# A change to a kernel

A Trainium2 kernel in Tile. Each change is traced through the code before it is run; then its result is given, and at the end why.

## The inputs

From the reference program:

~~~python
D_MODEL = 1024
BATCH = 1
SEQ = 1024
DEPTH = 2
N_MIXERS = 2
HG_HEADS = 8
HG_DK = D_MODEL // HG_HEADS
HG_DV = D_MODEL // HG_HEADS
HG_KDIM = HG_HEADS * HG_DK
HG_VDIM = HG_HEADS * HG_DV
HG_CHUNK = 64
N_HGRN = (DEPTH + 1) // 2
LRU_WIDTH = D_MODEL
LRU_BLOCKS = 4
LRU_BW = LRU_WIDTH // LRU_BLOCKS
CONV_WIDTH = 4
LRU_C = 8.0
N_LRU = DEPTH // 2
D_FF = ((8 * D_MODEL // 3 + 255) // 256) * 256
EPS = 1e-6
kernel_name = "hgrn2_rglru_interleaved_trunk"
_drawn_inputs = setup_inputs
def setup_inputs(seed: int = 0) -> dict:
    key = jax.random.key(seed)
    ks = jax.random.split(key, 24)
    f32 = jnp.float32
    D = D_MODEL
    def nrm(k, shape, fan_in):
        return jax.random.normal(k, shape, f32) * (fan_in ** -0.5)
    x = jax.random.normal(ks[0], (BATCH, SEQ, D), f32)
    norm_mix = 1.0 + 0.02 * jax.random.normal(ks[1], (DEPTH, D), f32)
    norm_ffn = 1.0 + 0.02 * jax.random.normal(ks[2], (DEPTH, D), f32)
    norm_final = 1.0 + 0.02 * jax.random.normal(ks[3], (D,), f32)
    hgrn_w_in = nrm(ks[4], (N_HGRN, D, 2 * HG_KDIM + 2 * HG_VDIM), D)
    hgrn_lb = 0.1 * jax.random.normal(ks[5], (N_HGRN + 1, HG_KDIM), f32)
    hgrn_norm = 1.0 + 0.02 * jax.random.normal(ks[6], (N_HGRN, HG_DV), f32)
    hgrn_w_out = nrm(ks[7], (N_HGRN, HG_VDIM, D), HG_VDIM)
    lru_w_in = nrm(ks[8], (N_LRU, D, 2 * LRU_WIDTH), D)
    lru_conv_w = nrm(ks[9], (N_LRU, CONV_WIDTH, LRU_WIDTH), CONV_WIDTH)
    lru_conv_b = 0.01 * jax.random.normal(ks[10], (N_LRU, LRU_WIDTH), f32)
    lru_wa = nrm(ks[11], (N_LRU, LRU_BLOCKS, LRU_BW, LRU_BW), LRU_BW)
    lru_ba = 0.01 * jax.random.normal(ks[12], (N_LRU, LRU_WIDTH), f32)
    lru_wx = nrm(ks[13], (N_LRU, LRU_BLOCKS, LRU_BW, LRU_BW), LRU_BW)
    lru_bx = 0.01 * jax.random.normal(ks[14], (N_LRU, LRU_WIDTH), f32)
    a0 = jax.random.uniform(ks[15], (N_LRU, LRU_WIDTH), f32, 0.9, 0.999)
    s = a0 ** (1.0 / LRU_C)
    lru_lambda = jnp.log(s) - jnp.log1p(-s)
    lru_w_out = nrm(ks[16], (N_LRU, LRU_WIDTH, D), LRU_WIDTH)
    ffn_w_in = nrm(ks[17], (DEPTH, D, 2 * D_FF), D)
    ffn_w_out = nrm(ks[18], (DEPTH, D_FF, D), D_FF)
    return {"x": x, "norm_mix": norm_mix, "norm_ffn": norm_ffn, "norm_final": norm_final,
            "hgrn_w_in": hgrn_w_in, "hgrn_lb": hgrn_lb, "hgrn_norm": hgrn_norm, "hgrn_w_out": hgrn_w_out,
            "lru_w_in": lru_w_in, "lru_conv_w": lru_conv_w, "lru_conv_b": lru_conv_b,
            "lru_wa": lru_wa, "lru_ba": lru_ba, "lru_wx": lru_wx, "lru_bx": lru_bx,
            "lru_lambda": lru_lambda, "lru_w_out": lru_w_out,
            "ffn_w_in": ffn_w_in, "ffn_w_out": ffn_w_out}
def setup_inputs(seed=0):
    import zlib
    import numpy as np
    out = dict(_drawn_inputs(seed))
    spreads = {}
    factors = {'norm_ffn': 2.933,
     'norm_final': 27.164,
     'hgrn_lb': 6.736,
     'hgrn_norm': 4.136,
     'lru_ba': 200.0,
     'lru_bx': 64.0,
     'lru_conv_b': 8.0,
     'lru_wa': 3.044}
    for name, (base, spread) in spreads.items():
        noise = np.random.default_rng([zlib.crc32(name.encode()), seed]).standard_normal(out[name].shape)
        drawn = base * np.exp(spread * noise) if base else spread * noise
        out[name] = __import__('jax').numpy.asarray(drawn.astype(out[name].dtype))
    for name, factor in factors.items():
        out[name] = (out[name] * factor).astype(out[name].dtype)
    return out
~~~

## The kernel

This version passes the check below.

~~~python
import math
from contextlib import ExitStack
import concourse.bass as bass
import concourse.tile as tile
from concourse import mybir
from concourse.masks import make_identity
from concourse._compat import with_exitstack
F32 = mybir.dt.float32
F32R = mybir.dt.float32r
I32 = mybir.dt.int32
U8 = mybir.dt.uint8
AF = mybir.ActivationFunctionType
ALU = mybir.AluOpType
P = 128
H = 512
EPS = 1e-6
GELU_C = 0.7978845608028654
N_ST, N_BC, N_OUT = 7000.0, 3000.0, 1500.0
G_LV, G_PK, G_PU, G_PO, LAG = 1300.0, 1000.0, 1500.0, 5500.0, 1000.0
@with_exitstack
def tile_trunk(
    ctx: ExitStack,
    tc: tile.TileContext,
    x: bass.AP,
    norm_mix: bass.AP,
    norm_ffn: bass.AP,
    norm_final: bass.AP,
    hgrn_w_in: bass.AP,
    hgrn_lb: bass.AP,
    hgrn_norm: bass.AP,
    hgrn_w_out: bass.AP,
    lru_w_in: bass.AP,
    lru_conv_w: bass.AP,
    lru_conv_b: bass.AP,
    lru_wa: bass.AP,
    lru_ba: bass.AP,
    lru_wx: bass.AP,
    lru_bx: bass.AP,
    lru_lambda: bass.AP,
    lru_w_out: bass.AP,
    ffn_w_in: bass.AP,
    ffn_w_out: bass.AP,
    out: bass.AP,
    stop: int = 99,
):
    nc = tc.nc
    _, S, D = x.shape
    KT = D // P
    NHALF = S // H
    CPH = H // P
    DFF = ffn_w_out.shape[1]
    NH = hgrn_w_in.shape[2] // (4 * P)
    NB = lru_wa.shape[1]
    cp = ctx.enter_context(tc.tile_pool(name="const", bufs=1))
    sp = ctx.enter_context(tc.tile_pool(name="work", bufs=2))
    ps = ctx.enter_context(tc.tile_pool(name="psum", bufs=8, space=bass.MemoryType.PSUM))
    dp = ctx.enter_context(tc.tile_pool(name="spill", bufs=1, space=bass.MemoryType.DRAM))
    keep = tc.keep_in_program_order
    fix = [True]
    def ordered(f):
        def g(*args, **kwargs):
            ins = f(*args, **kwargs)
            return keep(ins) if fix[0] else ins
        return g
    tt = ordered(nc.vector.tensor_tensor)
    ts = ordered(nc.vector.tensor_scalar)
    stt = ordered(nc.vector.scalar_tensor_tensor)
    vcopy = ordered(nc.vector.tensor_copy)
    act = ordered(nc.scalar.activation)
    dma = ordered(nc.sync.dma_start)
    mm = nc.tensor.matmul
    BUFS = {"slab": 57, "raw": 6, "whi": 6, "wlo": 6, "F": 1}
    def t2k(tag, name, dtype=F32):
        return sp.tile([P, H], dtype, tag=tag, name=name, bufs=BUFS.get(tag, 2))
    def slab(name, dtype=F32):
        return t2k("slab", name, dtype)
    def psb(name):
        return ps.tile([P, H], F32, tag="p", name=name, bufs=8)
    def pe(ins):
        return keep(ins)
    ident = cp.tile([P, P], F32, name="ident")
    make_identity(nc, ident[:])
    ones = cp.tile([P, P], F32, name="ones")
    nc.vector.memset(ones[:], 1.0)
    identi = cp.tile([P, P], U8, name="identi")
    nc.vector.tensor_copy(identi[:], ident[:])
    masks = {}
    for m in (1, 2, 4, 8, 16, 32):
        mf = t2k("D", f"mf{m}")[:, :P]
        nc.gpsimd.memset(mf, 0.0)
        v = mf.rearrange("p (b h m) -> p b h m", h=2, m=m)[:, :, 1, :]
        nc.gpsimd.memset(v, 1.0)
        nb = P // (2 * m)
        nc.gpsimd.affine_select(
            out=v, in_=v, pattern=[[-2 * m, nb], [0, m]], compare_op=ALU.is_ge, fill=0.0, base=0, channel_multiplier=1
        )
        nc.gpsimd.affine_select(
            out=v, in_=v, pattern=[[2 * m, nb], [0, m]], compare_op=ALU.is_ge, fill=0.0, base=m - 1, channel_multiplier=-1
        )
        mi = cp.tile([P, P], U8, name=f"mask{m}")
        nc.gpsimd.tensor_copy(mi[:], mf)
        masks[m] = mi
    xT = [cp.tile([P, S], F32, name=f"xT{d}") for d in range(KT)]
    def half_of(d, half):
        return xT[d][:, half * H : (half + 1) * H]
    ss0 = [cp.tile([P, CPH, 2], F32, name=f"ss0_{half}") for half in range(NHALF)]
    xr = {}
    def load_x(half):
        for j in range(D // H):
            for i in range(CPH):
                t0 = half * H + i * P
                xr[half, i, j] = slab(f"xr{half}_{i}_{j}")
                dma(xr[half, i, j][:], x[0, t0 : t0 + P, j * H : (j + 1) * H])
    def turn_x(half, ds, copy):
        for d in ds:
            pt = psb(f"ptx{half}_{d}")
            dj = (d * P) % H
            for i in range(CPH):
                pe(nc.tensor.transpose(pt[:, i * P : (i + 1) * P], xr[half, i, d * P // H][:, dj : dj + P], ident[:]))
            copy(half_of(d, half), pt[:])
    def square_x(half, i, j):
        junk = t2k("A", f"junk{half}_{i}_{j}")
        act(junk[:], xr[half, i, j][:], AF.Square, accum_out=ss0[half][:, i, j : j + 1])
    def factors_x(half):
        st = sp.tile([P, CPH], F32, tag="st0", name=f"st0_{half}")
        tt(st[:], ss0[half][:, :, 0], ss0[half][:, :, 1], ALU.add)
        return rsqrt(f"n0{half}", st[:], 1.0 / D, CPH)
    def split(name, src, tag="slab", lo_engine=None):
        hi = t2k({"slab": "slab", "w": "whi"}[tag], f"hi_{name}", F32R)
        lo = t2k({"slab": "slab", "w": "wlo"}[tag], f"lo_{name}", F32R)
        act(hi[:], src, AF.Copy)
        (lo_engine.tensor_tensor if lo_engine else tt)(lo[:], src, hi[:], ALU.subtract)
        return hi, lo
    def load(name, src):
        raw = t2k("raw", f"raw_{name}")
        w = raw[:]
        if len(src.shape) == 3:
            w = w.rearrange("p (k f) -> p k f", k=src.shape[1])
        dma(w, src)
        return raw[:]
    def w_cols(name, w, c0, tag="w", lo_engine=None):
        src = w[:, c0 : c0 + P].rearrange("(k p) f -> p k f", p=P)
        raws = [load(f"{name}_{j}", src[:, 4 * j : 4 * j + 4, :]) for j in range(KT // 4)]
        res = []
        for j, raw in enumerate(raws):
            hi, lo = split(f"{name}_{j}", raw, tag, lo_engine)
            res += [(hi[:, k * P : (k + 1) * P], lo[:, k * P : (k + 1) * P]) for k in range(4)]
        return res
    def w_row(name, w, r, lo_engine=None, tag="w"):
        raws = [load(f"{name}_{j}", w[r : r + P, j * H : (j + 1) * H]) for j in range(D // H)]
        res = []
        for j, raw in enumerate(raws):
            hi, lo = split(f"{name}_{j}", raw, tag, lo_engine)
            res += [(hi[:, k * P : (k + 1) * P], lo[:, k * P : (k + 1) * P]) for k in range(4)]
        return res
    clock = [0.0]
    jobs, cores = [], []
    def step(c):
        try:
            c[1] = clock[0] + next(c[0])
        except StopIteration:
            (cores if c in cores else jobs).remove(c)
    def tick(ns):
        clock[0] += ns
        for c in jobs[:]:
            if c[1] <= clock[0]:
                step(c)
        for c in cores[:2]:
            if c[1] <= clock[0] and (c is cores[0] or cores[0][2]["tail"]):
                step(c)
    def start(gen):
        c = [gen, clock[0]]
        jobs.append(c)
        return c
    def finish(c):
        while c in jobs:
            step(c)
    def gemm(pt, ops, first=True, last=True, skip=False, ns=648):
        n = len(ops)
        for i, ((wh, wl), (xh, xl)) in enumerate(ops):
            st = (first and i == 0, last and i == n - 1)
            pe(mm(pt, wh, xh, start=st[0], stop=False, skip_group_check=skip))
            pe(mm(pt, wh, xl, start=False, stop=False, skip_group_check=skip))
            pe(mm(pt, wl, xh, start=False, stop=st[1], skip_group_check=skip))
            tick(ns)
    def rsqrt(name, src, scale, n):
        m = sp.tile([P, n], F32, tag="rs_m", name=f"rm_{name}")
        ts(m[:], src, scale, EPS, ALU.mult, ALU.add)
        yi = sp.tile([P, n], I32, tag="rs_i", name=f"ri_{name}")
        ts(yi[:], m[:].bitcast(I32), -0.5, 1597463007.0, ALU.mult, ALU.add)
        y = yi[:].bitcast(F32)
        for it in range(3):
            a = sp.tile([P, n], F32, tag="rs_a", name=f"ra_{name}_{it}")
            yn = sp.tile([P, n], F32, tag="rs_y", name=f"ry_{name}_{it}")
            tt(a[:], y, y, ALU.mult)
            stt(a[:], a[:], -0.5, m[:], ALU.mult, ALU.mult)
            stt(yn[:], a[:], 1.5, y, ALU.add, ALU.mult)
            y = yn[:]
        return y
    def norm_stats(name, half):
        acc = t2k("u", f"acc_{name}")
        act(acc[:], half_of(0, half), AF.Square)
        for d in range(1, KT):
            sq = t2k("A", f"sq_{name}_{d}")
            act(sq[:], half_of(d, half), AF.Square)
            tt(acc[:], acc[:], sq[:], ALU.add)
        yield N_ST
        st = psb(f"st_{name}")
        for i in range(CPH):
            pe(mm(st[:, i : i + 1], acc[:, i * P : (i + 1) * P], ones[:, 0:1], start=True, stop=True))
        return rsqrt(name, st[:, :CPH], 1.0 / D, CPH)
    def row_scale(name, rs):
        dg = sp.tile([P, CPH, P], F32, tag="slab", name=f"dg_{name}", bufs=BUFS["slab"])
        tt(
            dg[:],
            ident[:].unsqueeze(1).to_broadcast([P, CPH, P]),
            rs.unsqueeze(2).to_broadcast([P, CPH, P]),
            ALU.mult,
        )
        yield N_BC
        bc = psb(f"bc_{name}")
        for i in range(CPH):
            pe(mm(bc[:, i * P : (i + 1) * P], ones[:], dg[:, i, :], start=True, stop=True))
        return bc
    hn = {}
    def norm_half(name, wname, wi, half, rs=None):
        nm = f"{name}{half}"
        if rs is None:
            rs = yield from norm_stats(nm, half)
        bc = yield from row_scale(nm, rs)
        hn[half] = []
        for d in range(KT):
            h = slab(f"hf_{nm}_{d}")
            stt(h[:], half_of(d, half), pc(wname, wi * KT + d), bc[:], ALU.mult, ALU.mult)
            hi, lo = split(f"hn_{nm}_{d}", h[:], lo_engine=nc.gpsimd if d % 2 else None)
            hn[half].append((hi[:], lo[:]))
            yield 0.0
    sops = {}
    def norm_strassen(name, wname, wi, half):
        nm = f"{name}{half}"
        rs = yield from norm_stats(nm, half)
        bc = yield from row_scale(nm, rs)
        K2 = KT // 2
        def normed(d):
            h = slab(f"hs_{nm}_{d}")
            stt(h[:], half_of(d, half), pc(wname, wi * KT + d), bc[:], ALU.mult, ALU.mult)
            return h
        if half == 0:
            sops["f"] = []
            for d in range(KT):
                h = normed(d)
                sops["f"].append(h)
                key = "11" if d < K2 else "21"
                sops.setdefault(key, []).append(split(f"b_{nm}_{d}", h[:], lo_engine=nc.gpsimd if d % 2 else None))
            return
        b11, b21 = sops["f"][:K2], sops["f"][K2:]
        pool = nc.gpsimd.tensor_tensor
        def part(key, j, src, on_pool):
            sops.setdefault(key, []).append(split(f"{key}_{nm}_{j}", src[:], lo_engine=nc.gpsimd if on_pool else None))
        b12, t = [], []
        for j in range(K2):
            t.append(normed(K2 + j))
            part("22", j, t[j], False)
        for j in range(K2):
            b12.append(normed(j))
            tt(t[j][:], t[j][:], b12[j][:], ALU.subtract)
            part("t3", j, t[j], False)
        for j in range(K2):
            tt(t[j][:], t[j][:], b11[j][:], ALU.add)
            part("t2", j, t[j], False)
            pool(b11[j][:], b12[j][:], b11[j][:], ALU.subtract)
            pool(b21[j][:], t[j][:], b21[j][:], ALU.subtract)
        for j in range(K2):
            part("t1", j, b11[j], False)
        for j in range(K2):
            part("t4", j, b21[j], False)
    def hn_ops(ws, half):
        return list(zip(ws, hn[half]))
    def add_x(d, half, po):
        xs = half_of(d, half)
        tt(xs, xs, po[:], ALU.add)
    rates = []
    def lower_bounds():
        lbm, lb0, lb1, omlb = small("lbm"), small("lb0"), small("lb1"), small("omlb")
        tt(lbm[:], pcs("lb", 0, KT), pcs("lb", KT, KT), ALU.max)
        tt(lb0[:], pcs("lb", 0, KT), lbm[:], ALU.subtract)
        tt(lb1[:], pcs("lb", KT, KT), lbm[:], ALU.subtract)
        act(lb0[:], lb0[:], AF.Exp)
        act(lb1[:], lb1[:], AF.Exp)
        tt(lb0[:], lb0[:], lb1[:], ALU.add)
        nc.vector.reciprocal(lb0[:], lb0[:])
        tt(omlb[:], lb1[:], lb0[:], ALU.mult)
        return omlb
    def hgrn(norms, after):
        w_in, w_out = hgrn_w_in[0], hgrn_w_out[0]
        KD = NH * P
        omlb = lower_bounds()
        ats = [sp.tile([P, CPH, P], F32, tag="slab", name=f"at{i}", bufs=BUFS["slab"]) for i in range(2)]
        for a in ats:
            nc.gpsimd.memset(a[:], 0.0)
        n_at = [0]
        state = {}
        def core(h, half, hd, qt, ft, kt, gt, vt, sink, flags):
            nm = f"{h}_{half}"
            ct = lambda a, c: a[:, c * P : (c + 1) * P]
            at = ats[n_at[0] % 2]
            n_at[0] += 1
            lv = psb(f"lv0_{nm}")
            for c in range(CPH):
                pe(mm(ct(lv, c), ct(kt, c), ct(qt, c), start=True, stop=True))
            nc.vector.copy_predicated(
                at[:], identi[:].unsqueeze(1).to_broadcast([P, CPH, P]), lv[:].rearrange("p (c t) -> p c t", t=P)
            )
            qp = t2k("D", f"qp_{nm}")
            tt(qp[:], qt[:], ft[:], ALU.mult)
            yield G_LV
            Tt = t2k("F", f"T_{nm}")
            T, off, m = ft[:], 0, 1
            while m < P:
                lv = psb(f"lv{m}_{nm}")
                if m < 64:
                    second = lambda a: a.rearrange("p (b h m) -> p b h m", h=2, m=m)[:, :, 1, :]
                    lvc = lambda c: lv[:, c * 64 : (c + 1) * 64]
                    for c in range(CPH):
                        pe(
                            mm(
                                lvc(c).rearrange("p (b m) -> p b m", m=m),
                                ct(kt, c),
                                second(ct(qp, c)),
                                start=True,
                                stop=True,
                            )
                        )
                    sel = at[:].rearrange("p c (b h m) -> p c b h m", h=2, m=m)[:, :, :, 1, :]
                    msk = second(masks[m][:]).unsqueeze(1).to_broadcast([P, CPH, P // (2 * m), m])
                else:
                    for c in range(CPH):
                        pe(
                            mm(
                                lv[0:64, c * 64 : (c + 1) * 64],
                                kt[:, c * P : c * P + 64],
                                qp[:, c * P + 64 : (c + 1) * P],
                                start=True,
                                stop=True,
                            )
                        )
                n2 = H // (2 * m)
                Tv = T.rearrange("p (n h) -> p n h", h=2)
                qv = qp[:].rearrange("p (n h m) -> p n h m", h=2, m=m)[:, :, 1, :]
                kv = kt[:].rearrange("p (n h m) -> p n h m", h=2, m=m)[:, :, 0, :]
                tt(kv, kv, Tv[:, :, 1:2].to_broadcast([P, n2, m]), ALU.mult)
                tt(qv, qv, Tv[:, :, 0:1].to_broadcast([P, n2, m]), ALU.mult)
                Tn = Tt[:, off : off + n2]
                off += n2
                tt(Tn, Tv[:, :, 0], Tv[:, :, 1], ALU.mult)
                if m < 64:
                    nc.vector.copy_predicated(
                        sel, msk, lv[:, : CPH * 64].rearrange("p (c b m) -> p c b m", c=CPH, m=m)
                    )
                else:
                    nc.scalar.copy(at[0:64, :, 64:P], lv[0:64, : CPH * 64].rearrange("p (c t) -> p c t", t=64))
                T, m = Tn, 2 * m
                yield G_LV
            pk = psb(f"pk_{nm}")
            for c in range(CPH):
                pe(nc.tensor.transpose(ct(pk, c), ct(kt, c), ident[:]))
            kT = slab(f"kT_{nm}")
            act(kT[:], pk[:], AF.Copy)
            yield G_PK
            pu = psb(f"pu_{nm}")
            vs = lambda c: vt[c // 2][:, (c % 2) * 2 * P + hd * P : (c % 2) * 2 * P + (hd + 1) * P]
            Ss = [state.get(h)]
            St = slab(f"S_{nm}")
            for c in range(CPH):
                pe(mm(ct(pu, c), ct(kT, c), vs(c), start=True, stop=True))
            for c in range(CPH):
                if half == NHALF - 1 and c == CPH - 1:
                    continue
                S1 = ct(St, c)
                if Ss[-1] is None:
                    nc.vector.tensor_copy(S1, ct(pu, c))
                else:
                    stt(S1, Ss[-1], T[:, c : c + 1], ct(pu, c), ALU.mult, ALU.add)
                Ss.append(S1)
            state[h] = Ss[-1]
            yield G_PU
            po = psb(f"po_{nm}")
            for c in range(CPH):
                pe(mm(ct(po, c), at[:, c, :], vs(c), start=True, stop=Ss[c] is None))
                if Ss[c] is not None:
                    pe(mm(ct(po, c), ct(qp, c), Ss[c], start=False, stop=True))
            sq = t2k("A", f"osq_{nm}")
            act(sq[:], po[:], AF.Square)
            ss = sp.tile([P, CPH], F32, tag="ss", name=f"ss_{nm}")
            nc.vector.tensor_reduce(
                ss[:], sq[:].rearrange("p (c v) -> p c v", v=P), mybir.AxisListType.X, ALU.add
            )
            rs = rsqrt(f"o{nm}", ss[:], 1.0 / P, CPH)
            on = slab(f"on_{nm}")
            tt(
                on[:].rearrange("p (c v) -> p c v", v=P),
                po[:].rearrange("p (c v) -> p c v", v=P),
                rs.unsqueeze(2).to_broadcast([P, CPH, P]),
                ALU.mult,
            )
            flags["tail"] = True
            yield G_PO
            pt = psb(f"pt_{nm}")
            for c in range(CPH):
                pe(nc.tensor.transpose(ct(pt, c), ct(on, c), ident[:]))
            og = t2k("B", f"og_{nm}")
            stt(og[:], pt[:], pc("hn", 0), gt[:], ALU.mult, ALU.mult)
            sink[half] = split(f"o{nm}", og[:])
        def silu_from(o, name, pt):
            sg = t2k("A", f"sg_{name}")
            act(sg[:], pt[:], AF.Sigmoid)
            tt(o[:], sg[:], pt[:], ALU.mult)
            return o
        def drain(n=0):
            while len(cores) > n:
                step(cores[0])
        def drain_tail(n=0):
            for c in cores[: max(len(cores) - n, 0)]:
                while c in cores and not c[2]["tail"]:
                    step(c)
        def value_weights(hp):
            c0 = 2 * KD + hp * 2 * P
            wv = []
            src = w_in[:, c0 : c0 + 2 * P].rearrange("(k p) f -> p k f", p=P)
            raws = [load(f"v{hp}_{j}", src[:, 2 * j : 2 * j + 2, :]) for j in range(KT // 2)]
            for j, raw in enumerate(raws):
                hi, lo = split(f"v{hp}_{j}", raw, "w", None if hp else nc.gpsimd)
                wv += [(hi[:, k * 2 * P : (k + 1) * 2 * P], lo[:, k * 2 * P : (k + 1) * 2 * P]) for k in range(2)]
            return wv
        def values_start(wv, side):
            pvs = [psb(f"pv_0_0_{c2}") for c2 in range(CPH // 2)]
            for k in range(KT):
                side(k)
                (xh, xl), (wh, wl) = hn[0][k], wv[k]
                for c in range(CPH):
                    t = slice(c * P, (c + 1) * P)
                    o = pvs[c // 2][:, (c % 2) * 2 * P : (c % 2 + 1) * 2 * P]
                    pe(mm(o, xh[:, t], wh, start=k == 0 and c % 2 == 0, stop=False, skip_group_check=True))
                    pe(mm(o, xh[:, t], wl, start=False, stop=False, skip_group_check=True))
                    pe(mm(o, xl[:, t], wh, start=False, stop=k == KT - 1, skip_group_check=True))
            vt = []
            for c2 in range(CPH // 2):
                vt.append(slab(f"vt_0_0_{c2}"))
                act(vt[-1][:], pvs[c2][:], AF.Copy)
            return vt
        def values(hp, half, wv):
            vt = []
            for c2 in range(CPH // 2):
                pv = psb(f"pv_{hp}_{half}_{c2}")
                for cc in range(2):
                    t = slice((2 * c2 + cc) * P, (2 * c2 + cc + 1) * P)
                    ops = [((xh[:, t], xl[:, t]), w) for (xh, xl), w in zip(hn[half], wv)]
                    gemm(pv[:, cc * 2 * P : (cc + 1) * 2 * P], ops, ns=327)
                if c2 == 0 and hp:
                    drain_tail(1 - half)
                vt.append(slab(f"vt_{hp}_{half}_{c2}"))
                act(vt[-1][:], pv[:], AF.Copy)
            return vt
        def unit(h, half, hd, ws, vt, sink):
            wf, wq, wg = ws
            nm = f"{h}_{half}"
            pf = psb(f"pf_{nm}")
            gemm(pf[:], hn_ops(wf, half))
            drain_tail(1)
            kt = slab(f"k_{nm}")
            ft = t2k("E", f"f_{nm}")
            act(kt[:], pf[:], AF.Sigmoid, scale=-1.0)
            ts(kt[:], kt[:], omlb[:, h : h + 1], None, ALU.mult)
            ts(ft[:], kt[:], -1.0, 1.0, ALU.mult, ALU.add)
            pq = psb(f"pq_{nm}")
            gemm(pq[:], hn_ops(wq, half))
            qt = silu_from(t2k("B", f"q_{nm}"), f"q{nm}", pq)
            pg = psb(f"pg_{nm}")
            gemm(pg[:], hn_ops(wg, half))
            drain(1)
            gt = silu_from(slab(f"g_{nm}"), f"g{nm}", pg)
            flags = {"tail": False}
            cores.append([core(h, half, hd, qt, ft, kt, gt, vt, sink, flags), clock[0] + LAG, flags])
        def out_w(hp, j, tag="w"):
            res = []
            for h in (2 * hp, 2 * hp + 1):
                hi, lo = split(f"ho{h}_{j}", load(f"ho{h}_{j}", w_out[h * P : (h + 1) * P, j * H : (j + 1) * H]), tag)
                res.append((hi, lo))
            return res
        def out_pair(hp, j, ws, halves=range(NHALF)):
            sk = sinks[2 * hp : 2 * hp + 2]
            for i in range(H // P):
                d, q = j * H // P + i, slice(i * P, (i + 1) * P)
                for hf in halves:
                    while cores and any(hf not in t for t in sk):
                        step(cores[0])
                    po = psb(f"ho_{hp}_{d}_{hf}")
                    gemm(po[:], [((w[0][:, q], w[1][:, q]), (t[hf][0][:], t[hf][1][:])) for w, t in zip(ws, sk)])
                    add_x(d, hf, po)
        sinks = []
        for h in range(NH):
            if h == 2:
                rates.extend(decay_rates())
            hp, hd = h // 2, h % 2
            sink = {}
            sinks.append(sink)
            if hd == 0:
                wv = value_weights(hp)
                if h == 0:
                    vts = [values_start(wv, norms[0])]
                    n1 = norms[1]()
                else:
                    vts = [values(hp, half, wv) for half in range(NHALF)]
            ws = [
                w_cols(f"{n}{h}", w_in, c0 + h * P, "slab" if h == 0 and c0 != KD else "w")
                for n, c0 in (("f", KD), ("q", 0), ("g", 3 * KD))
            ]
            fix[0] = False
            unit(h, 0, hd, ws, vts[0], sink)
            if h == 0:
                finish(n1)
                vts.append(values(hp, 1, wv))
            unit(h, 1, hd, ws, vts[1], sink)
            if hd == 0 and 0 < h < NH - 2:
                for j in range(D // H):
                    out_pair(hp - 1, j, out_w(hp - 1, j))
        last = [
            (hp, j, out_w(hp, j, tag)) for hp, tag in ((NH // 2 - 2, "w"), (NH // 2 - 1, "slab")) for j in range(D // H)
        ]
        for args in last:
            out_pair(*args, [0])
        n0 = start(after(0))
        for args in last:
            out_pair(*args, [1])
        drain()
        return [n0, start(after(1))]
    def decay_rates():
        sw, sden, ssq, sser = small("sw"), small("sden"), small("ssq"), small("sser")
        nhz, ncz = small("nhz"), small("ncz")
        lam = pcs("lam", 0, KT)
        keep(act(sw[:], lam, AF.Abs))
        act(sw[:], sw[:], AF.Exp, scale=-1.0)
        keep(ts(sden[:], sw[:], 2.0, None, ALU.add))
        nc.vector.reciprocal(sden[:], sden[:])
        tt(sw[:], sw[:], sden[:], ALU.mult)
        tt(ssq[:], sw[:], sw[:], ALU.mult)
        ts(sser[:], ssq[:], 1.0 / 17, 1.0 / 15, ALU.mult, ALU.add)
        for n in (13, 11, 9, 7, 5, 3, 1):
            tt(sser[:], sser[:], ssq[:], ALU.mult)
            ts(sser[:], sser[:], 1.0 / n, None, ALU.add)
        tt(sser[:], sser[:], sw[:], ALU.mult)
        ts(sw[:], lam, -1.0, 0.0, ALU.mult, ALU.max)
        stt(sw[:], sser[:], 2.0, sw[:], ALU.mult, ALU.add)
        ts(nhz[:], sw[:], 4.0, None, ALU.mult)
        ts(ncz[:], sw[:], -8.0, None, ALU.mult)
        return nhz, ncz
    def lru(norms, after):
        w_in, w_out = lru_w_in[0], lru_w_out[0]
        TB = lru_wa.shape[2] // P
        W = NB * TB * P
        tails, carry = {}, {}
        nhz, ncz = rates
        def conv_half(n, half, ws):
            res = []
            for i in range(TB):
                c = n * TB + i
                nm = f"{c}_{half}"
                pu = psb(f"pu_{nm}")
                gemm(pu[:], hn_ops(ws[i], half))
                uc = slab(f"uc_{nm}")
                act(uc[:], pu[:], AF.Identity, bias=pc("cb", c), scale=pc("cw", 3 * KT + c))
                for s in (1, 2, 3):
                    w = pc("cw", (3 - s) * KT + c)
                    stt(uc[:, s:H], pu[:, 0 : H - s], w, uc[:, s:H], ALU.mult, ALU.add)
                    if half:
                        stt(uc[:, 0:s], tails[c][:, 3 - s : 3], w, uc[:, 0:s], ALU.mult, ALU.add)
                if half + 1 < NHALF:
                    tails[c] = sp.tile([P, 3], F32, tag="tail", name=f"tail_{nm}")
                    nc.vector.tensor_copy(tails[c][:], pu[:, H - 3 : H])
                res.append((uc, split(f"uc{nm}", uc[:])))
            return res
        def conv_w(n):
            return [w_cols(f"u{n * TB + i}", w_in, W + (n * TB + i) * P, "w", nc.gpsimd) for i in range(TB)]
        def gelu_w(c):
            return w_cols(f"y{c}", w_in, c * P, "w", nc.gpsimd)
        def gelu2(c, half, wy):
            nm = f"{c}_{half}"
            py = psb(f"py_{nm}")
            gemm(py[:], hn_ops(wy, half))
            y2 = slab(f"y2_{nm}")
            act(y2[:], py[:], AF.Square, scale=math.sqrt(0.044715))
            stt(y2[:], y2[:], 1.0, py[:], ALU.add, ALU.mult)
            act(y2[:], y2[:], AF.Tanh, scale=GELU_C)
            stt(y2[:], y2[:], 1.0, py[:], ALU.add, ALU.mult)
            return y2
        def recur(n, ucs, y2s, res, hold):
            wab = []
            for gname, w in (("a", lru_wa[0]), ("x", lru_wx[0])):
                raw = load(f"{gname}{n}", w[n].rearrange("(k p) f -> p k f", p=P))
                wab.append(split(f"{gname}{n}", raw, "w", nc.gpsimd))
            for half in range(NHALF):
                gates, ths = [], []
                for i in range(TB):
                    c = n * TB + i
                    nm = f"{c}_{half}"
                    for gi, bname in enumerate(("ba", "bx")):
                        pg = psb(f"pg{gi}_{nm}")
                        wh, wl = wab[gi]
                        cols = [slice((k * TB + i) * P, (k * TB + i + 1) * P) for k in range(TB)]
                        us = [ucs[half][k][1] for k in range(TB)]
                        gemm(
                            pg[:],
                            [((wh[:, q], wl[:, q]), (u[0][:], u[1][:])) for q, u in zip(cols, us)],
                        )
                        g = t2k("E" if gi else "B", f"gt{gi}_{nm}")
                        keep(act(g[:], pg[:], AF.Sigmoid, bias=pc(bname, c)))
                        gates.append(g)
                for i in range(TB):
                    c = n * TB + i
                    ths.append(t2k("D", f"th_{c}_{half}"))
                    keep(act(ths[i][:], gates[2 * i][:], AF.Tanh, scale=nhz[:, c : c + 1]))
                for i in range(TB):
                    c = n * TB + i
                    r, th = gates[2 * i], ths[i]
                    keep(act(r[:], r[:], AF.Exp, scale=ncz[:, c : c + 1]))
                    stt(th[:], r[:], 1.0, th[:], ALU.add, ALU.mult)
                    ts(r[:], th[:], -1.0, 1.0, ALU.mult, ALU.add)
                    stt(th[:], r[:], 1.0, th[:], ALU.add, ALU.mult)
                for i in range(TB):
                    c = n * TB + i
                    nm = f"{c}_{half}"
                    r, ig, th = gates[2 * i], gates[2 * i + 1], ths[i]
                    uc = ucs[half][i][0]
                    keep(act(th[:], th[:], AF.Sqrt))
                    nc.gpsimd.tensor_tensor(ig[:], ig[:], uc[:], ALU.mult)
                    tt(th[:], th[:], ig[:], ALU.mult)
                    hs = t2k("A", f"hs_{nm}")
                    nc.vector.tensor_tensor_scan(
                        hs[:], r[:], th[:], carry[c][:] if half else 0.0, ALU.mult, ALU.add
                    )
                    if half + 1 < NHALF:
                        carry[c] = sp.tile([P, 1], F32, tag="carry", name=f"carry_{nm}")
                        nc.vector.tensor_copy(carry[c][:], hs[:, H - 1 : H])
                    hold[i, half] = hs
                    if (i, half) in y2s:
                        mixed(n, i, half, y2s, res, hold)
                yield half
        def mixed(n, i, half, y2s, res, hold):
            y2 = y2s[i, half]
            stt(y2[:], hold[i, half][:], 0.5, y2[:], ALU.mult, ALU.mult)
            res[i, half] = split(f"my{n * TB + i}_{half}", y2[:])
        def project(n, my, ws, halves=range(NHALF)):
            for d in range(KT):
                for hf in halves:
                    po = psb(f"po_l{n}_{d}_{hf}")
                    ms = [my[i, hf] for i in range(len(ws))]
                    gemm(po[:], [(w[d], (m[0][:], m[1][:])) for w, m in zip(ws, ms)])
                    add_x(d, hf, po)
        def project_w(n, tag="w"):
            return [w_row(f"lo{n}_{i}", w_out, (n * TB + i) * P, nc.gpsimd, tag) for i in range(TB)]
        finish(norms[0])
        prev = None
        for n in range(NB):
            wu = conv_w(n)
            ucs = [conv_half(n, 0, wu)]
            y2s = {}
            c0 = n * TB
            if n == 0:
                wy = gelu_w(c0)
                y2s[0, 0] = gelu2(c0, 0, wy)
                finish(norms[1])
                ucs.append(conv_half(n, 1, wu))
                y2s[0, 1] = gelu2(c0, 1, wy)
            else:
                ucs.append(conv_half(n, 1, wu))
                wy = gelu_w(c0)
                for half in range(NHALF):
                    y2s[0, half] = gelu2(c0, half, wy)
                if n < NB - 1:
                    ws = project_w(n - 1)
                    project(n - 1, prev, ws, [0])
                    project(n - 1, prev, ws, [1])
            if n == NB - 1:
                wl = project_w(n, "slab")
            my, hold = {}, {}
            wys = {}
            for half in recur(n, ucs, y2s, my, hold):
                for i in range(1, TB):
                    wys[i] = wys.get(i) or gelu_w(c0 + i)
                    y2s[i, half] = gelu2(c0 + i, half, wys[i])
                    mixed(n, i, half, y2s, my, hold)
            if n < NB - 1:
                prev = my
        ws = project_w(NB - 2)
        project(NB - 2, prev, ws, [0])
        project(NB - 1, my, wl, [0])
        n0 = start(after(0))
        project(NB - 2, prev, ws, [1])
        project(NB - 1, my, wl, [1])
        return [n0, start(after(1))]
    def ffn(l, norms, after):
        w_in, w_out = ffn_w_in[l], ffn_w_out[l]
        NF = DFF // P
        K2 = KT // 2
        hd = [dp.tile([P, S], F32, name=f"hd{l}_{f}") for f in range(NF)]
        add = nc.gpsimd.tensor_tensor
        def products(pts, name, srcs, op, first=True):
            ws = [split(f"{name}_{i}", src, "w") for i, src in enumerate(srcs)]
            for k in range(K2):
                q = slice(k * P, (k + 1) * P)
                for pt, (hi, lo) in zip(pts, ws):
                    xh, xl = sops[op][k]
                    gemm(pt[:], [((hi[:, q], lo[:, q]), (xh[:], xl[:]))], first and k == 0, True, True)
        def product(pt, name, src, op, first=True):
            products([pt], name, [src], op, first)
        def quarter(f, up, j):
            src = w_in[j * D // 2 : (j + 1) * D // 2, up * DFF + f * P : up * DFF + (f + 1) * P]
            return load(f"fi{l}_{f}_{up}_{j}", src.rearrange("(k p) f -> p k f", p=P))
        def begin(f):
            nm = f"{l}_{f}"
            a11, a12 = quarter(f, 0, 0), quarter(f, 0, 1)
            pa, pb = psb(f"pa_{nm}"), psb(f"pb_{nm}")
            product(pa, f"a11_{nm}", a11, "11")
            product(pb, f"a12_{nm}", a12, "21")
            c11 = t2k("A", f"c11_{nm}")
            act(c11[:], pa[:], AF.Copy)
            tt(c11[:], c11[:], pb[:], ALU.add)
            act(c11[:], c11[:], AF.Silu)
            return a11, a12, pa, c11
        def sums(f, a11, a12):
            a21, a22 = quarter(f, 1, 0), quarter(f, 1, 1)
            s1, s2 = t2k("D", f"s1_{l}_{f}")[:], t2k("E", f"s2_{l}_{f}")[:]
            add(s1, a21, a22, ALU.add)
            add(s2, s1, a11, ALU.subtract)
            add(a12, a12, s2, ALU.subtract)
            add(a11, a11, a21, ALU.subtract)
            return s1, s2, a11, a12, a22
        def store(f, half, t):
            nc.sync.dma_start(hd[f][:, half * H : (half + 1) * H], t[:])
        def rest(f, a11, a12, pa, c11):
            nm = f"{l}_{f}"
            s1, s2, s3, s4, a22 = sums(f, a11, a12)
            pc_, pd = psb(f"pc_{nm}"), psb(f"pd_{nm}")
            product(pa, f"s2_{nm}", s2, "t2", False)
            u2 = t2k("B", f"u2_{nm}")
            act(u2[:], pa[:], AF.Copy)
            product(pc_, f"s1_{nm}", s1, "t1")
            product(pa, f"s3_{nm}", s3, "t3", False)
            u3 = t2k("u", f"u3_{nm}")
            act(u3[:], pa[:], AF.Copy)
            c22 = t2k("u", f"c22_{nm}")
            tt(c22[:], u3[:], pc_[:], ALU.add)
            product(pd, f"a22_{nm}", a22, "t4")
            tt(u3[:], u3[:], pd[:], ALU.subtract)
            tt(c11[:], c11[:], u3[:], ALU.mult)
            store(f, 0, c11)
            product(pc_, f"s4_{nm}", s4, "22", False)
            tt(u2[:], u2[:], pc_[:], ALU.add)
            act(u2[:], u2[:], AF.Silu)
            tt(u2[:], u2[:], c22[:], ALU.mult)
            store(f, 1, u2)
        def rest_pair(begun):
            F2 = range(len(begun))
            ss = [sums(f, *begun[f][:2]) for f in F2]
            banks = lambda n: [psb(f"{n}_{l}_{f}") for f in F2]
            col = lambda i: [t[i] for t in ss]
            p3, p7 = banks("p3"), banks("p7")
            products(p3, f"s4_{l}", col(3), "22")
            products(p7, f"s3_{l}", col(2), "t3")
            pas = [b[2] for b in begun]
            products(pas, f"s2_{l}", col(1), "t2", False)
            u2, u3 = [], []
            for f in F2:
                u2.append(t2k("B", f"u2_{l}_{f}"))
                u3.append(t2k("u", f"u3_{l}_{f}"))
                act(u2[f][:], pas[f][:], AF.Copy)
                tt(u3[f][:], u2[f][:], p7[f][:], ALU.add)
                tt(u2[f][:], u2[f][:], p3[f][:], ALU.add)
            p5, p4 = banks("p5"), banks("p4")
            products(p5, f"s1_{l}", col(0), "t1")
            for f in F2:
                tt(u2[f][:], u2[f][:], p5[f][:], ALU.add)
                act(u2[f][:], u2[f][:], AF.Silu)
                c22 = t2k("F", f"c22_{l}_{f}")
                tt(c22[:], u3[f][:], p5[f][:], ALU.add)
                tt(c22[:], c22[:], u2[f][:], ALU.mult)
                store(f, 1, c22)
            products(p4, f"a22_{l}", col(4), "t4")
            for f in F2:
                c11 = begun[f][3]
                tt(u3[f][:], u3[f][:], p4[f][:], ALU.subtract)
                tt(c11[:], c11[:], u3[f][:], ALU.mult)
                store(f, 0, c11)
        NJ, DG = NF // 2, KT // 2
        sub, plus = ALU.subtract, ALU.add
        ht = {}
        def h_tile(f, half):
            ht[f, half] = slab(f"ht{l}_{f}_{half}")
            keep(nc.sync.dma_start(ht[f, half][:], hd[f][:, half * H : (half + 1) * H]))
            return ht[f, half][:]
        def w_part(name, f, cols, tag="raw"):
            raw = t2k(tag, f"raw_{name}")
            keep(nc.sync.dma_start(raw[:], w_out[f * P : (f + 1) * P, cols * H : (cols + 1) * H]))
            return raw[:]
        def pair(name, wsrc, xsrc, w_lo=None):
            w = split(f"w{name}", wsrc, "w", w_lo)
            return w, split(f"x{name}", xsrc)
        def mul(pt, ops, first=False, tiles=range(DG)):
            (wh, wl), (xh, xl) = ops
            for i in tiles:
                q = slice(i * P, (i + 1) * P)
                gemm(pt[i][:], [((wh[:, q], wl[:, q]), (xh[:], xl[:]))], first, True, True)
        def loads(r, j):
            nm = f"{l}_{r}_{j}"
            top, bot = 2 * j, 2 * j + 1
            if r == 0:
                return w_part(f"a11{nm}", top, 0, "slab"), h_tile(top, 1), w_part(f"a12{nm}", bot, 0, "slab"), h_tile(bot, 1)
            if r == 3:
                return (w_part(f"a22{nm}", bot, 1),)
            res = w_part(f"a11{nm}", top, 0), w_part(f"a21{nm}", top, 1), w_part(f"a22{nm}", bot, 1)
            if r == 1:
                return res + (h_tile(top, 0), h_tile(bot, 0))
            return res + (w_part(f"a12{nm}", bot, 0, "slab"),)
        def items(r, j, ld):
            nm = f"{l}_{r}_{j}"
            top, bot = 2 * j, 2 * j + 1
            if r == 0:
                return pair(f"1{nm}", ld[0], ld[1], nc.gpsimd), pair(f"2{nm}", ld[2], ld[3], nc.gpsimd)
            if r == 3:
                return pair(f"4{nm}", ld[0], ht[bot, 1][:], nc.gpsimd), None
            a11, a21, a22 = ld[:3]
            s1, s2 = t2k("D", f"ds1{nm}"), t2k("E", f"ds2{nm}")
            if r == 1:
                b11, b21, b12, b22 = ht[top, 1][:], ht[bot, 1][:], ld[3], ld[4]
                keep(add(s1[:], a21, a22, plus))
                keep(add(s2[:], s1[:], a11, sub))
                t2 = t2k("A", f"dt2{nm}")
                tt(b11, b12, b11, sub)
                tt(t2[:], b22, b11, sub)
                tt(b21, b21, t2[:], sub)
                return pair(f"6{nm}", s2[:], t2[:]), pair(f"5{nm}", s1[:], b11)
            a12 = ld[3]
            b12, b22 = ht[top, 0][:], ht[bot, 0][:]
            keep(add(s1[:], a11, a21, sub))
            keep(add(s2[:], a22, s1[:], sub))
            keep(add(s2[:], a12, s2[:], sub))
            tt(b12, b22, b12, sub)
            return pair(f"7{nm}", s1[:], b12), pair(f"3{nm}", s2[:], b22)
        def close_a(r):
            for i in range(DG):
                d, half = [(i, 1), (i, 0), (DG + i, 0), (DG + i, 1)][r]
                add_x(d, half, pa[i])
        def close_b(r):
            for i in range(DG):
                d, half = [(i, 1), (DG + i, 0), (i, 0)][r]
                add_x(d, half, pb[i])
        seq = [(r, j) for r in range(4) for j in range(NJ)]
        lds, its = {}, {}
        def ahead(n, n_ld):
            for m in range(n_ld + 1):
                if n + m < len(seq) and n + m not in lds:
                    lds[n + m] = loads(*seq[n + m])
            if n < len(seq) and n not in its:
                its[n] = items(*seq[n], lds[n])
        finish(norms[0])
        begun = [begin(0), begin(1)]
        finish(norms[1])
        rest_pair(begun)
        for f in range(2, NF - 1):
            rest(f, *begin(f))
        b0 = begin(NF - 1)
        for n in range(2):
            lds[n] = loads(*seq[n])
        rest(NF - 1, *b0)
        sops.clear()
        pa, pb = [[psb(f"p{n}_{l}_{i}") for i in range(DG)] for n in "ab"]
        res = []
        late = None
        ahead(0, 1)
        for n, (r, j) in enumerate(seq):
            ahead(n + 1, 1)
            for m in (2, 3) if r == 3 else ():
                ahead(n + m, 1)
            ia, ib = its[n]
            mul(pa, ia, n == 0)
            if late:
                rb, jb, ops = late
                mul(pb, ops, rb < 2 and jb == 0)
                if jb == NJ - 1:
                    close_b(rb)
                    if rb == 2:
                        res.append(start(after(0)))
            late = ib and (r, j, ib)
            if j == NJ - 1:
                close_a(r)
        return res + [start(after(1))]
    def final_half(half):
        stats = norm_stats(f"fin{half}", half)
        d0 = next(stats)
        for d in range(KT):
            ts(half_of(d, half), half_of(d, half), pc("fin", d), None, ALU.mult)
        yield d0
        try:
            next(stats)
        except StopIteration as e:
            rs = e.value
        for i in range(CPH):
            t0 = half * H + i * P
            for g in range(KT // 4):
                pt = psb(f"ptf{half}_{i}_{g}")
                for j in range(4):
                    pe(nc.tensor.transpose(pt[:, j * P : (j + 1) * P], xT[4 * g + j][:, t0 : t0 + P], ident[:]))
                ot = t2k("raw", f"ot{half}_{i}_{g}")
                if g % 2:
                    ts(ot[:], pt[:], rs[:, i : i + 1], None, ALU.mult)
                else:
                    act(ot[:], pt[:], AF.Copy, scale=rs[:, i : i + 1])
                nc.sync.dma_start(out[0, t0 : t0 + P, g * H : (g + 1) * H], ot[:])
            yield N_OUT
    def dump():
        for d in range(KT):
            nc.sync.dma_start(out[0, d * P : (d + 1) * P, :], xT[d][:])
    def nothing():
        return
        yield
    phases = [
        (hgrn, lambda hf: norm_strassen("n1", "ffn", 0, hf)),
        (lambda n, ah: ffn(0, n, ah), lambda hf: norm_half("n2", "mix", 1, hf)),
        (lru, lambda hf: norm_strassen("n3", "ffn", 1, hf)),
        (lambda n, ah: ffn(1, n, ah), final_half),
    ]
    load_x(0)
    vecs = [
        ("mix", norm_mix.rearrange("l (k p) -> (l k) p", p=P)),
        ("ffn", norm_ffn.rearrange("l (k p) -> (l k) p", p=P)),
        ("fin", norm_final.rearrange("(k p) -> k p", p=P)),
        ("lb", hgrn_lb.rearrange("l (k p) -> (l k) p", p=P)),
        ("hn", hgrn_norm.rearrange("l (k p) -> (l k) p", p=P)),
        ("cw", lru_conv_w.rearrange("j l (k p) -> (j l k) p", p=P)),
        ("cb", lru_conv_b.rearrange("l (k p) -> (l k) p", p=P)),
        ("ba", lru_ba.rearrange("l (k p) -> (l k) p", p=P)),
        ("bx", lru_bx.rearrange("l (k p) -> (l k) p", p=P)),
        ("lam", lru_lambda.rearrange("l (k p) -> (l k) p", p=P)),
    ]
    rows = t2k("F", "rows")[:, :P]
    nrows = sum(v.shape[0] for _, v in vecs)
    col = {}
    r0 = 0
    for name, v in vecs:
        dma(rows[r0 : r0 + v.shape[0], :], v)
        col[name] = r0
        r0 += v.shape[0]
    for j in range(D // H):
        for i in range(CPH):
            square_x(0, i, j)
    turn_x(0, range(KT // 2), vcopy)
    turn_x(0, range(KT // 2, KT), lambda o, i: act(o, i, AF.Copy))
    rs0 = factors_x(0)
    prm_ps = psb("prm_ps")
    pe(nc.tensor.transpose(prm_ps[:, :nrows], rows[:nrows, :], ident[:nrows, :nrows]))
    prm = cp.tile([P, P], F32, name="prm")
    vcopy(prm[:, :nrows], prm_ps[:, :nrows])
    def pc(name, i):
        return prm[:, col[name] + i : col[name] + i + 1]
    def pcs(name, i, n):
        return prm[:, col[name] + i : col[name] + i + n]
    def small(name, n=KT):
        return cp.tile([P, n], F32, name=name)
    norm0 = norm_half("n0", "mix", 0, 0, rs0)
    next(norm0)
    def first_half(k):
        if k == 0:
            load_x(1)
        next(norm0, None)
        square_x(1, k % CPH, k // CPH)
    def second_half():
        def job():
            for d in range(KT):
                turn_x(1, [d], vcopy if d % 2 else lambda o, i: act(o, i, AF.Copy))
                yield 0.0
            yield from norm_half("n0", "mix", 0, 1, factors_x(1))
        return start(job())
    norms = [first_half, second_half]
    for i, (ph, ah) in enumerate(phases):
        if i == stop:
            dump()
            return
        norms = ph(norms, ah if i + 1 != stop else (lambda hf: nothing()))
    for n in norms:
        finish(n)
_INS = [
    "x", "norm_mix", "norm_ffn", "norm_final", "hgrn_w_in", "hgrn_lb", "hgrn_norm", "hgrn_w_out",
    "lru_w_in", "lru_conv_w", "lru_conv_b", "lru_wa", "lru_ba", "lru_wx", "lru_bx", "lru_lambda",
    "lru_w_out", "ffn_w_in", "ffn_w_out",
]
_OUTS = [((1, 1024, 1024), "float32")]
def kernel(**inputs):
    import numpy as _np
    import concourse.bacc as _bacc
    import concourse.tile as _tile
    from concourse import mybir as _mybir
    from concourse.bass_utils import run_bass_kernel_spmd as _run
    nc = _bacc.Bacc("TRN2", target_bir_lowering=False, num_devices=1)
    arrays, args = {}, []
    for name in _INS:
        a = _np.ascontiguousarray(inputs[name])
        arrays[f"in_{name}_dram"] = a
        args.append(nc.dram_tensor(f"in_{name}_dram", a.shape, _mybir.dt.from_np(a.dtype), kind="ExternalInput").ap())
    for i, (shape, dtype) in enumerate(_OUTS):
        dt = _mybir.dt.from_np(_np.dtype(dtype))
        args.append(nc.dram_tensor(f"out_{i}_dram", shape, dt, kind="ExternalOutput").ap())
    with _tile.TileContext(nc) as tc:
        tile_trunk(tc, *args)
    r = _run(nc, [arrays], core_ids=[0])
    return r.results[0]["out_0_dram"]
~~~

## The check

Each version is built for the chip and then run in the instruction-level simulator with its race detector on. The run must end, and the outputs must be finite and agree with the reference within bounds. A version can fail by a data race, a semaphore race, a deadlock, NaN or inf, wrong values, a read of memory that it has not written, or a refusal by the build. The simulator fills memory that was never written with NaN and refuses most reads of bytes that still belong to an earlier tile. Tile gives a tile its slot at its first write; tiles of one tag take their slots in the order in which the code first writes them, while other ready work may be reordered; a deadlock over slots is found when the kernel is built.

## Change 1, to the kernel above

~~~diff
--- before.py
+++ after.py
@@ -663,11 +663,14 @@
         for n in range(NB):
             wu = conv_w(n)
             ucs = [conv_half(n, 0, wu)]
-            y2s = {}
+            y2s, wys = {}, {}
             c0 = n * TB
             if n == 0:
                 wy = gelu_w(c0)
                 y2s[0, 0] = gelu2(c0, 0, wy)
+                wys = {i: gelu_w(c0 + i) for i in range(1, TB)}
+                for i in wys:
+                    y2s[i, 0] = gelu2(c0 + i, 0, wys[i])
                 finish(norms[1])
                 ucs.append(conv_half(n, 1, wu))
                 y2s[0, 1] = gelu2(c0, 1, wy)
@@ -683,9 +686,10 @@
             if n == NB - 1:
                 wl = project_w(n, "slab")
             my, hold = {}, {}
-            wys = {}
             for half in recur(n, ucs, y2s, my, hold):
                 for i in range(1, TB):
+                    if (i, half) in y2s:
+                        continue
                     wys[i] = wys.get(i) or gelu_w(c0 + i)
                     y2s[i, half] = gelu2(c0 + i, half, wys[i])
                     mixed(n, i, half, y2s, my, hold)
~~~

### Trace

1. Hunks, in order.
   - Hunk 1a: `y2s, wys = {}, {}` moves the creation of `wys` to the top of each `n` trip. It touches Python state only.
   - Hunk 1b, in the `n == 0` branch: `wys = {i: gelu_w(c0 + i) for i in range(1, TB)}`, then `gelu2(c0 + i, 0, wys[i])`, both ahead of `finish(norms[1])` and `conv_half(n, 1, wu)`. It touches tags `raw`, `whi`, `wlo`, `slab` and one PSUM bank of tag `p`.
   - Hunk 2: the later `wys = {}` goes, and `if (i, half) in y2s: continue` is added to the loop over `recur`.

2. Sizes. `LRU_BW` is 256, so `TB = lru_wa.shape[2] // P` = 2; `NB` = 4 and `KT` = 8. `range(1, TB)` is just i = 1, so the new dict holds one weight column, `gelu_w(1)`.

3. Is the consumer loop still right? At n = 0, half 0, `recur` reaches i = 1 and finds `(1, 0) in y2s`, so it calls `mixed` itself before `yield half`. The loop then meets `continue`, so the product is formed once. At half 1, (1, 1) is absent; `wys.get(1)` returns the early weights, and `gelu2` and `mixed` run. At n = 1 to 3, `wys` is an empty dict from the top of the trip, as in the old code. Names and values line up: `y2s[1, 0]` is written by `gelu2(1, 0, ...)` from `hn[0]`, which `finish(norms[0])` built. No wrong value comes from here.

4. What do the moved weights cost in slots? `gelu_w` calls `w_cols(..., "w", nc.gpsimd)`. That makes KT // 4 = 2 raws, each split into a `whi` tile and a `wlo` tile. `BUFS` gives `"whi": 6, "wlo": 6`.
   - `wu = conv_w(0)`: TB = 2 columns, 2 tiles each, 4 `whi` and 4 `wlo`.
   - `wy = gelu_w(0)`: 2 more, total 6 of each.
   - `wys[1] = gelu_w(1)`: 2 more, total 8 of each.

5. Are any of the first six already dead when tiles 7 and 8 are first written? Their last readers decide.
   - `wu` tiles: read by `conv_half(n, 0, wu)`, and again by `ucs.append(conv_half(n, 1, wu))`, which stands after the new lines.
   - `wy` tiles: read by `gelu2(c0, 0, wy)`, and again by `y2s[0, 1] = gelu2(c0, 1, wy)`, also after them.
   So all six slots of each tag are held until half-1 matmuls that come later in the code. A tile's release depends on all its accessors. In the code before the change, the third `gelu_w` came only inside the `recur` loop, after both of those reads, so the demand was exactly 6.

6. Can the half-1 matmuls run early and free a slot? `gemm` issues each one as `pe(mm(...))`, and `pe` is `return keep(ins)`, with `keep = tc.keep_in_program_order`. It has no test of `fix[0]`, unlike `ordered`. So the PE order is `gelu2(0,0)`, `gelu2(1,0)`, then `conv_half(0,1)`, then `gelu2(0,1)`.
   The chain is: the matmuls of `gelu2(1, 0, wys[1])` read the hi tile of `y1_0`. Its first write is `act(hi[:], src, AF.Copy)`, which needs a `whi` slot. The earliest possible release is the first `wu` tile, whose last reader is in `conv_half(0, 1, wu)`. That reader is pinned on the PE behind `gelu2(1, 0)`. The circle is closed.

7. Does the freedom on the other engines help? After `fix[0] = False`, `act` and `tt` may be reordered, but that moves the split no earlier than its slot. `wlo` has the same six-of-six cycle. Jobs stepped by `tick` for `norms[1]` take `slab` tiles, not `whi`, so they release nothing there. Nor is there a second set of weights: `t2k` passes one `bufs` count per tag.

8. Remaining places. The early `y2_1_0` takes one of the 57 `slab` slots for longer; the total live set is not needed for the finding. Its PSUM tile `py_1_0` is read by ordinary activations and `stt`, released soon, and uses one bank. Operands are the same forms as before: Square, Tanh and `stt` with one PSUM input.

9. Weighing. The bookkeeping of `y2s` and `wys` is sound. The fault is eight live weight tiles on six slots, with the PE's fixed order putting the users of the seventh ahead of the last users of the first six. It holds on every schedule, and slot allocation when the kernel is built should meet it before any simulation. The forecast is a deadlock over the `whi`/`wlo` slots.

Verdict before the run: it deadlocks (chance of passing: 4 in 100).

### Result

The version deadlocked.

~~~text
DeadlockException: Deadlock detected!
Tile hi_y1_0_11760 (needed by I-11762, InstActivation from kernel.py::62) is waiting for a slot of tag 'whi' of pool 'work' (bufs=6); all of that tag's slots are held by hi_u0_0_11520, hi_u0_1_11524, hi_u1_0_11532, hi_u1_1_11536, hi_y0_0_11665, hi_y0_1_11669.
Tile raw_u3_0_12096 (needed by I-12097, InstDMACopy from kernel.py::62) is waiting for a slot of tag 'raw' of pool 'work' (bufs=6); all of that tag's slots are held by raw_a0_11902, raw_u2_0_12084, raw_u2_1_12086, raw_x0_11908, raw_y1_0_11756, raw_y1_1_11758.
If the tiles on a line above must be live at the same time, raise bufs= for their tag or give some of them another tag.
  line 1016, in kernel: with _tile.TileContext(nc) as tc:
~~~

## Trying a fix

Step 6 found this fault. `hi_y1_0` waits while `hi_u0_*`, `hi_u1_*` and `hi_y0_*` hold all six `whi` slots; the stalled splits also leave `raw_y1_*` and `raw_a0`/`raw_x0` in `raw`. The early column needs four slots outside `whi` and `wlo`; `slab` supplies them without a larger pool.

~~~diff
--- before.py
+++ after.py
@@ -582,6 +582,6 @@
         def conv_w(n):
             return [w_cols(f"u{n * TB + i}", w_in, W + (n * TB + i) * P, "w", nc.gpsimd) for i in range(TB)]
-        def gelu_w(c):
-            return w_cols(f"y{c}", w_in, c * P, "w", nc.gpsimd)
+        def gelu_w(c, tag="w"):
+            return w_cols(f"y{c}", w_in, c * P, tag, nc.gpsimd)
         def gelu2(c, half, wy):
             nm = f"{c}_{half}"
@@ -669,5 +669,5 @@
                 wy = gelu_w(c0)
                 y2s[0, 0] = gelu2(c0, 0, wy)
-                wys = {i: gelu_w(c0 + i) for i in range(1, TB)}
+                wys = {i: gelu_w(c0 + i, "slab") for i in range(1, TB)}
                 for i in wys:
                     y2s[i, 0] = gelu2(c0 + i, 0, wys[i])
~~~

Six weight tiles of each kind stay on the six `whi` and `wlo` slots, so `gelu2(1, 0)` no longer waits for `conv_half(0, 1)`. The new load is on `slab`: 32 tiles of `hn`, 12 of `ucs`, 3 early `y2` and 4 weight tiles make 51 of 57, with a few temporaries of the norm beside them. Earlier phase tiles die ahead in PE order, and n = 0 has no `prev`. An overlooked holder is the remaining risk, and it looks small. Chance of passing: 90 in 100.

The patched version passed the check.

The run confirms that the patched version builds and passes the check; it was not run on a chip. It does not confirm the forecast's 51 of 57, since a pass prints no slot counts. The patch cures the fault and keeps the early `gelu2(1, 0)` and the single load of its weights. It gives up four `slab` slots, which those weights hold until `gelu2(1, 1)`.

## Why change 1 failed

A tile that waits for a slot must not have a reader that stands, in an order the code fixes, ahead of the last reader of every tile that holds one of the slots. That a slot stays held until its tile's last use is Tile's rule; the fixed order comes from `pe`, which returns `keep(ins)`.

Before the change, the second `gelu_w` at n = 0 stood in the `recur` loop, after both last reads.

On a chip. The build stops while the instructions are being ordered, so no program exists and nothing reaches a chip.

The trace in hindsight. The forecast was right. Step 6 decided it, on the count of steps 4 and 5.

One side remark is false. Step 5 says "the third `gelu_w` came only inside the `recur` loop"; at n = 0 it is the second call, after `gelu_w(c0)`. The demand of 6 it was used for recounts correctly.

Steps 5 and 7 give `wlo` the same cycle. The arithmetic holds, 8 on 6, but the message names only `whi` and `raw`; each lo is computed from its hi, so it comes later. The patched version takes the early tiles off both tags. Step 8 left the slab total open; the patched version, which places four more tiles there, builds.

To carry over. When weights are loaded earlier so that work moves ahead of a second pass over older weights, count the live tiles of their tag against `bufs`, and see whether the matmul order places the new tile's readers before the last readers of the old ones.
